# A change to a kernel

A Trainium2 kernel in raw Bass. Each change is traced through the code before it is run; then its result is given, and at the end why.

## The inputs

From the reference program:

~~~python
D_MODEL = 1024
BATCH = 1
SEQ = 512
DEPTH = 2
MLSTM_HEADS = 4
MLSTM_DH = 64
MLSTM_CHUNK = 64
CONV_K = 4
HGRN_HEADS = 4
HGRN_DK = 64
HGRN_DV = 64
HGRN_CHUNK = 32
SWA_Q_HEADS = 8
SWA_KV_HEADS = 2
SWA_DH = 64
WINDOW = 128
ROPE_THETA = 500000.0
ROT_DIM = SWA_DH // 4
D_FF = 4 * D_MODEL
PLE_DIM = 256
EPS = 1e-6
MLSTM_W = MLSTM_HEADS * MLSTM_DH
HGRN_KW = HGRN_HEADS * HGRN_DK
HGRN_VW = HGRN_HEADS * HGRN_DV
SWA_QW = SWA_Q_HEADS * SWA_DH
SWA_KVW = SWA_KV_HEADS * SWA_DH
MIX_W = MLSTM_W + HGRN_VW + SWA_QW
IN_SPLITS = (MLSTM_W, MLSTM_W, MLSTM_W, MLSTM_W, MLSTM_HEADS, MLSTM_HEADS,
             HGRN_KW, HGRN_KW, HGRN_VW, HGRN_VW, SWA_QW, SWA_KVW, SWA_KVW)
IN_W = 4 * MLSTM_W + 2 * MLSTM_HEADS + 2 * HGRN_KW + 2 * HGRN_VW + SWA_QW + 2 * SWA_KVW
N_MEM = 256
HEAD_DIM = 64
ROT_DIM_2 = HEAD_DIM // 4
NEG_INF = -1e30
N_MIXERS = 3
A_HEADS = D_MODEL // HEAD_DIM
A_WIDTH = A_HEADS * HEAD_DIM
A_PATTERNS = ((128, 1), (512, 4), (2048, 16))
A_BLOCK = 64
def setup_inputs(seed=0):
    out = dict(first_inputs(seed))
    for name, value in second_inputs(seed + 1).items():
        if name != "x":
            out[name + "_2"] = value
    return out
def setup_inputs(seed=0):
    import zlib
    import numpy as np
    out = dict(_drawn_inputs(seed))
    spreads = {}
    factors = {'mlstm_conv_b': 6.901,
     'mlstm_norm_g': 3.26,
     'hgrn_lb_logits': 8.0,
     'hgrn_norm_g': 3.203,
     'swa_q_norm_g': 8.0,
     'swa_k_norm_g': 8.0,
     'swa_sinks': 47.648,
     'ple_norm_g': 7.457,
     'ple_post_norm_g': 2.795,
     'b_lam_q1_2': 64.0,
     'b_lam_k1_2': 64.0,
     'b_lam_q2_2': 200.0,
     'b_lam_k2_2': 8.0,
     'b_sub_g_2': 15.405,
     'mix_pre_g_2': 2.777,
     'mix_post_g_2': 3.032,
     'mem_pre_g_2': 3.566,
     'mem_post_g_2': 3.25,
     'ffn_post_g_2': 3.587}
    for name, (base, spread) in spreads.items():
        noise = np.random.default_rng([zlib.crc32(name.encode()), seed]).standard_normal(out[name].shape)
        drawn = base * np.exp(spread * noise) if base else spread * noise
        out[name] = jnp.asarray(drawn.astype(out[name].dtype))
    for name, factor in factors.items():
        out[name] = (out[name] * factor).astype(out[name].dtype)
    return out
~~~

## The kernel

This version passes the check below. Parts that the changes do not touch are left out, as marked.

~~~python
from contextlib import ExitStack
import numpy as np
import concourse.bass as bass
from concourse import mybir
F32 = mybir.dt.float32
F32R = mybir.dt.float32r
I32 = mybir.dt.int32
U8 = mybir.dt.uint8
ALU = mybir.AluOpType
ACT = mybir.ActivationFunctionType
P = 128
S = 512
ST = S // P
D = 1024
DT = D // P
# ... lines 16 to 19 left out
LAYERS = 2
# ... lines 21 to 23 left out
SLOTS = 4
# ... lines 25 to 72 left out
def constants():
# ... lines 74 to 88 left out
    count = (abs(delta) <= 64) * 1 + ((delta % 4 == 0) & (abs(delta) <= 256)) + ((delta % 16 == 0) & (abs(delta) <= 1024))
# ... lines 90 to 100 left out
class Counts:
# ... lines 102 to 105 left out
    def count(self, sem, more=1):
        n = self.n[sem.name] = self.n.get(sem.name, 0) + more
        per = self.per.get(sem.name, 0) if self.reg is not None else 0
        return self.reg * per + n if per else n
# ... lines 110 to 115 left out
    def add(self, sem, more):
# ... lines 117 to 138 left out
def build(nc, dram, out):
    ctx = ExitStack()
    with ctx:
        sem = lambda name: ctx.enter_context(nc.semaphore(name))
# ... lines 143 to 151 left out
        KB = 1024
        x = place("x", [P, DT, S])
        at_a, at_b = region(32 * KB), region(32 * KB)
        a_op = (place("a_hi", [P, DT, S], F32R, at_a), place("a_lo", [P, DT, S], F32R, at_a + 16 * KB))
# ... lines 156 to 189 left out
        root_cols = der[:, 58:62]
# ... lines 191 to 225 left out
        bank = [ctx.enter_context(nc.psum_tensor(f"bank{i}", [P, S], F32)) for i in range(8)]
        SUM_BANK, X_SUM_BANK = 2, 5
# ... lines 228 to 230 left out
        def unit_bank(u):
            return G_BANK[(u + (2 if u >= BLOCK_2 else 1)) % 4]
        loaded, vec_loaded, stored = sem("loaded"), sem("vec_loaded"), sem("stored")
        x_landed = [sem(f"x_landed{k}") for k in range(DT)]
        w_landed = [sem(f"w_landed{i}") for i in range(SLOTS)]
        w_hi_ready, w_lo_ready, unit_done, bank_free = sem("w_hi_ready"), sem("w_lo_ready"), sem("unit_done"), sem("bank_free")
        x_ready, a_hi_ready, a_ready = sem("x_ready"), sem("a_hi_ready"), sem("a_ready")
        h_hi_ready, h_ready = sem("h_hi_ready"), sem("h_ready")
        act_made, f_ready, y_zero = sem("act_made"), sem("f_ready"), sem("y_zero")
        sq_ready, sq_added, sum_ready, root_ready, recip_ready = (
            sem("sq_ready"), sem("sq_added"), sem("sum_ready"), sem("root_ready"), sem("recip_ready"))
        y_squared, x_squared, r_spread = sem("y_squared"), sem("x_squared"), sem("r_spread")
# ... lines 243 to 245 left out
        y_scaled, x_finished = sem("y_scaled"), sem("x_finished")
# ... lines 247 to 275 left out
        def col(name, layer=0, k=0):
            base, width = VCOL[name]
            return vec[:, base + layer * width + k:base + layer * width + k + 1]
# ... lines 279 to 310 left out
        def _(sp):
# ... lines 312 to 318 left out
            def load_rest():
# ... lines 320 to 322 left out
                sp.dma_start(mem[:, :, :], dram["mem"].rearrange("p (a b) -> p a b", a=DT)).then_inc(mem_first_landed, 16)
            for u, (at, kt) in enumerate(STREAM):
                if u >= SLOTS:
                    sp.wait_ge(unit_done, u - SLOTS + 1)
                if kt:
                    sp.dma_start(w_raw[:, u % SLOTS, 0:kt * P], dram["weights"][at, :, 0:kt * P]).then_inc(w_landed[u % SLOTS], 16)
                else:
                    sp.dma_start(w_raw[:, u % SLOTS, :].rearrange("p (n c) -> p n c", n=4),
                                 dram["weights"][at:at + 4, :, 0:2 * P].rearrange("n p c -> p n c")).then_inc(w_landed[u % SLOTS], 16)
# ... lines 332 to 335 left out
            for k in range(DT):
                if k % 2 == 0:
                    sp.wait_ge(x_ready, X_TILES - DT + k // 2 + 1)
                else:
                    sp.wait_ge(x_finished, k // 2 + 1)
                sp.dma_start(out[:, k * S:(k + 1) * S], x[:, k, :]).then_inc(stored, 16)
            sp.wait_ge(stored, 16 * DT)
        @block.tensor
        def _(pe):
            c = Counts(pe)
            mm = pe.matmul
            def unit(op, kt=8, cols=S, ready=None):
                u = c.unit
                pe.wait_ge(w_lo_ready, c.by_unit(u + 1))
                if c.begun(u - 3):
                    pe.wait_ge(bank_free, c.by_unit(u - 3))
                for k in range(kt):
                    if ready is not None:
                        pe.wait_ge(ready, c.count(ready))
                    last = products(u, k, op, kt, cols)
                last.then_inc(unit_done, 1)
# ... lines 357 to 365 left out
            def pair(op, ready, cols=S, at=(None, None), behind=None):
                u = c.unit
                pe.wait_ge(w_lo_ready, u + 2)
                if at[0] is not None and u > 0:
                    pe.wait_ge(bank_free, u)
                elif u - 2 > 0:
                    pe.wait_ge(bank_free, u - 2)
                for k in range(8):
                    pe.wait_ge(ready, c.count(ready))
                    last = products(u, k, op, 8, cols, at=at[0])
                    if k == 7:
                        last.then_inc(unit_done, 1)
                    last = products(u + 1, k, op, 8, cols, at=at[1])
                    if k == 7:
                        last.then_inc(unit_done, 1)
# ... lines 381 to 390 left out
            def y_columns():
                pe.wait_ge(sq_added, c.count(sq_added, 7))
                pe.wait_ge(root_ready, c.groups)
                column_sums(SUM_BANK, sq_sum, True, False)
                pe.wait_ge(y_squared, c.count(y_squared))
                column_sums(SUM_BANK, y[:, 18, :], False, True)
                spread_root(SUM_BANK)
            def x_columns(k):
                for j in ((k - 1,) if 0 < k < 7 else (6, 7) if k == 7 else ()):
                    pe.wait_ge(x_squared, c.count(x_squared))
                    column_sums(X_SUM_BANK, y[:, 8 + j, :], j == 0, j == 7)
            def spread_root(b):
                pe.wait_ge(recip_ready, c.groups)
                for tb in range(ST):
                    last = mm(bank[b][:, qs(tb)], root_cols[:, tb:tb + 1].broadcast_to([P, P]), ident, start=True, stop=True)
                last.then_inc(r_spread, 1)
            def sum_squares(cols=S):
                pe.wait_ge(sq_added, c.count(sq_added, 8))
                if c.groups > 0:
                    pe.wait_ge(root_ready, c.groups)
# ... lines 411 to 413 left out
            def memory():
                pe.wait_ge(lam_made, c.count(lam_made))
                mm(bank[7][:, 0:2], ones.broadcast_to([P, P]), lam_e, start=True, stop=True).then_inc(lam_summed, 1)
            def mix1(l):
# ... lines 418 to 420 left out
                def half():
                    u, h = c.unit, turn_of["half"]
                    n = u - first
                    if h == 0:
                        pe.wait_ge(w_lo_ready, u + 1)
                        if n >= 7:
                            pe.wait_ge(bank_free, u - 1)
                        elif n >= 5:
                            pe.wait_ge(bank_free, first + 4)
                        elif u - 3 > 0:
                            pe.wait_ge(bank_free, u - 3)
                    for k in range(4 * h, 4 * h + 4):
                        last = products(u, k, a, 8, S, at=bank_in(first, u))
                    if h:
                        last.then_inc(unit_done, 1)
# ... lines 436 to 445 left out
                def prepare():
                    pe.wait_ge(gates_made, l + 1)
                    pe.wait_ge(bank_free, first + 5)
                    pe.wait_ge(root_ready, c.groups)
# ... lines 450 to 556 left out
                def window_scores(s):
                    n, j, q = 16 * l + s, s // 4, s % 4
                    if s == 0:
                        pe.wait_ge(g_roped, 5 * (l + 1))
                        pe.wait_ge(h_taken, 32 * (l + 1))
                        pe.wait_ge(bank_free, first + WIN_T)
# ... lines 563 to 590 left out
                def out_begun(tiles):
# ... lines 592 to 595 left out
                    for k in tiles:
                        pe.wait_ge(h_ready, c.count(h_ready))
                        for v_ in range(2):
                            last = products(u + v_, k, operands(1, l)[1], 8, S, order=OUT_ORDER)
                            if k == OUT_ORDER[-1]:
                                last.then_inc(unit_done, 1)
# ... lines 602 to 716 left out
            def ffn1(l):
                a, h = operands(1, l)
                def chunk(first=False):
                    if first:
                        pe.wait_ge(e_taken, 8 * l + 4)
                        pair(a, a_ready)
                        pe.wait_ge(e_taken, 8 * (l + 1))
                        unit(a)
                        sum_squares()
                    for j in range(3 if first else 0, 8):
                        unit(a)
                    for j in range(8):
                        unit(h, ready=h_ready if j == 0 else None)
# ... lines 730 to 733 left out
            def proj(l):
                base = c.unit
                pe.wait_ge(p_ready, c.count(p_ready, 2))
                for part in range(2):
                    u = c.unit
                    pe.wait_ge(w_lo_ready, u + 1)
                    for j in range(4):
                        if part == 0:
                            pe.wait_ge(bank_free, u - 3 + j)
# ... lines 743 to 753 left out
                        last.then_inc(e_made if j < 3 else unit_done, 1)
# ... lines 755 to 763 left out
            def fused(l):
# ... lines 765 to 767 left out
                def half(h):
                    u = c.unit
                    if h == 0:
                        pe.wait_ge(w_lo_ready, u + 1)
                        pe.wait_ge(bank_free, first if u == first + 2 else u - 1)
                    for k in range(4 * h, 4 * h + 4):
                        last = products(u, k, a, 8, S, at=pair_bank(first, u))
                    if h:
                        last.then_inc(unit_done, 1)
# ... lines 777 to 780 left out
                def score(p, q):
                    n = steps + 4 * p + q
                    if q == 0:
                        pe.wait_ge(f_roped, 2 * (pairs + p + 1))
                        if p == 0:
                            pe.wait_ge(bank_free, first + 3)
# ... lines 787 to 815 left out
                def rotate(r, k):
                    pe.wait_ge(bank_free, first + 3 * r + k + 1)
# ... lines 818 to 824 left out
                def values(r):
                    pe.wait_ge(bank_free, first + 3 * r + 3)
# ... lines 827 to 832 left out
                def out_begun(tiles):
                    for k in tiles:
                        u = c.unit
                        if k == 0:
                            pe.wait_ge(w_lo_ready, u + 2)
                            pe.wait_ge(bank_free, first + 3 * PAIRS)
                            if diff:
                                pe.wait_ge(n_applied, 6)
                        pe.wait_ge(h_ready, c.count(h_ready))
                        last = products(u, k, a, 8, S, at=W_BANK[0])
                        if k == 7:
                            last.then_inc(unit_done, 1)
                        last = products(u + 1, k, a, 8, S, at=W_BANK[1])
                        if k == 7:
                            last.then_inc(unit_done, 1)
                            c.unit += 2
                def norm_sums(tiles):
                    pe.wait_ge(n_squared, tiles[-1] + 1)
# ... lines 851 to 854 left out
                def norm_spread(p):
                    pe.wait_ge(n_recip_made, 1 if p < 6 else 2)
                    if p == 0:
                        pe.wait_ge(bank_free, first + 3 * PAIRS)
# ... lines 859 to 943 left out
            def cross(l):
                a, h = operands(2, l)
                first, heads = c.unit, C_HEADS * l
                def half(k0):
                    u = c.unit
                    if k0 == 0:
                        pe.wait_ge(w_lo_ready, u + 1)
                        pe.wait_ge(bank_free, first if u == first + 2 else u - 1)
                    for k in range(k0, k0 + 4):
                        last = products(u, k, a, 8, S, at=pair_bank(first, u))
                    if k0:
                        last.then_inc(unit_done, 1)
                        c.unit += 1
                def values(i):
                    if i == 0:
                        pe.wait_ge(bank_free, first)
# ... lines 960 to 963 left out
                def scores(n):
                    pe.wait_ge(bank_free, first + max(2 * n + 2, 3))
                    if n == 0:
                        pe.wait_ge(root_ready, c.groups)
# ... lines 968 to 994 left out
                def out_begun(tiles):
                    for k in tiles:
                        u = c.unit
                        if k == 0:
                            pe.wait_ge(w_lo_ready, u + 2)
                            pe.wait_ge(bank_free, first + 8)
                        pe.wait_ge(h_ready, c.count(h_ready))
                        last = products(u, k, h, 8, S, at=W_BANK[0])
                        if k == 7:
                            last.then_inc(unit_done, 1)
                        last = products(u + 1, k, h, 8, S, at=W_BANK[1])
                        if k == 7:
                            last.then_inc(unit_done, 1)
# ... lines 1008 to 1043 left out
            def ffn2(l):
                a, h = operands(2, l)
                def chunk(tiles, first=False):
                    if first:
                        pair(a, a_ready, behind=x_columns)
                        unit(a)
                        spread_root(X_SUM_BANK)
                    for _ in range(3 if first else 0, 2 * tiles):
                        unit(a)
                    unit(h, kt=tiles, ready=h_ready)
                    for _ in range(7):
                        unit(h, kt=tiles)
# ... lines 1056 to 1071 left out
        def _(act):
# ... lines 1073 to 1075 left out
            def split_hi():
# ... lines 1077 to 1079 left out
                act.wait_ge(w_landed[u % SLOTS], c.by_unit(16 * (u // SLOTS + 1), 4))
                if c.begun(u - SLOTS + 1):
                    act.wait_ge(unit_done, c.by_unit(u - SLOTS + 1))
                f(w_hi[:, u % SLOTS, 0:widths[u]], w_raw[:, u % SLOTS, 0:widths[u]], ACT.Copy).then_inc(w_hi_ready, 1)
                c.next += 1
            def step(work=None):
                if work is not None:
                    work(c.unit)
                if c.next < c.unit + SLOTS:
                    split_hi()
                c.unit += 1
# ... lines 1091 to 1100 left out
            def root_of_columns(b):
                act.wait_ge(sum_ready, c.count(sum_ready))
                act.wait_ge(recip_ready, c.groups)
                c.groups += 1
                f(root_cols, bank[b][:, 0:ST], ACT.Sqrt, bias=eps, scale=1.0 / D).then_inc(root_ready, 1)
# ... lines 1106 to 1109 left out
            def taken(u):
                act.wait_ge(bank_free, c.by_unit(u + 1))
            def square(src, cols=S):
# ... lines 1113 to 1115 left out
                f(sq[:, n % 2, 0:cols], src, ACT.Square).then_inc(sq_ready, 1)
                c.squares += 1
            def root_of_mean(cols=S):
                act.wait_ge(sum_ready, c.count(sum_ready))
                if c.groups > 0:
                    act.wait_ge(recip_ready, c.groups)
                c.groups += 1
                f(root[:, 0:cols], bank[SUM_BANK][:, 0:cols], ACT.Sqrt, bias=eps, scale=1.0 / D).then_inc(root_ready, 1)
            def round_x(dst, k, gain, squared=True):
                act.wait_ge(x_ready, c.count(x_ready))
                f(dst[0][:, k, :], x[:, k, :], ACT.Copy, scale=gain).then_inc(a_hi_ready, 1)
                if squared:
                    square(x[:, k, :])
            def load(l):
                act.wait_ge(vec_loaded, 16)
                act.wait_ge(lam_made, c.count(lam_made))
                load_sqrt()
                for k in range(DT):
                    act.wait_ge(x_landed[k], 16)
                    f(a_op[0][:, k, :], x[:, k, :], ACT.Copy, scale=col("in_g", 0, k)).then_inc(a_hi_ready, 1)
# ... lines 1136 to 1151 left out
            def tables(stack):
                act.wait_ge(angles_made, c.count(angles_made))
                f(sin_t[:, :], ang[stack - 1][:, 0, :], ACT.Sin)
                f(cos_t[:, :], ang[stack - 1][:, 2, :], ACT.Sin, bias=half_pi, scale=-1.0)
            def mix1(l):
                first = c.unit
                def finish(n):
                    act.wait_ge(bank_free, first + n + 1)
# ... lines 1160 to 1227 left out
                def squares(tiles, srcs):
                    for t, src in zip(tiles, srcs):
                        f(y[:, t, :], src, ACT.Square).then_inc(g_sq, 1)
# ... lines 1231 to 1392 left out
            def out1(l):
# ... lines 1394 to 1396 left out
                act.wait_ge(ple_landed, c.count(ple_landed, 16))
                for k in range(2):
                    f(p_hi[:, k, :], ple[:, k, :], ACT.Copy).then_inc(p_hi_ready, 1)
                for k in range(8):
                    step(lambda u: round_x(a, k, col("mlp_g", l, k)))
# ... lines 1402 to 1411 left out
            def ffn1(l):
                a, h = operands(1, l)
                def chunk(first=False, last=False):
                    for j in range(8):
                        def hidden(u):
                            taken(u)
                            f(y[:, 20 + j % 2, :], y[:, 16 + j % 2, :], ACT.Square)
                            f(h[0][:, j, :], y[:, 16 + j % 2, :], ACT.Square).then_inc(h_hi_ready, 1)
                        step(hidden)
                        if first and j == 2:
                            root_of_mean()
                    for k in range(8):
                        step((lambda u: round_x(a, k, col("ple_g", l, k))) if last else None)
                ahead(c.unit + 3)
                chunk(first=True)
                with c.loop(FFN1_CHUNKS - 2, {}, 16):
                    chunk()
                if l == 1:
                    tables(2)
                chunk(last=True)
            def gate(l):
                h = operands(1, l)[1]
                ahead(c.unit + 3)
                root_of_mean()
                for k in range(8):
                    def sigmoid(u):
                        taken(u)
                        f(y[:, k, :], y[:, k, :], ACT.Sigmoid).then_inc(act_made, 1)
                    step(sigmoid)
                    if k > 1:
                        round_x(h, k - 2, next_gain(l, k - 2))
                load_sqrt()
                for k in (6, 7):
                    round_x(h, k, next_gain(l, k))
            def next_gain(l, k):
                return col("in_g", l + 1, k) if l + 1 < LAYERS else col("mix_pre", 0, k)
            def out2(l, mixed=False):
# ... lines 1449 to 1459 stand in the diff
                            f(b_op[0][:, j, 0:MEM], mem[:, j, :], ACT.Copy, scale=col("mem_kv", l, j)).then_inc(h_hi_ready, 1)
                    step(squares)
            def post(name):
                root_of_columns(SUM_BANK)
                for k in range(8):
                    if name is not None:
                        round_x(a_op, k, col(name[0], name[1], k), squared=False)
                        f(y[:, 8 + k, :], x[:, k, :], ACT.Square).then_inc(x_squared, 1)
            def ahead(limit):
                for _ in range(c.next, limit + 1):
                    split_hi()
            def fused(l):
                first, pairs, steps = c.unit, PAIRS * l, 4 * PAIRS * l
                diff = l == 1
# ... lines 1474 to 1491 left out
                def out_rounded(tiles):
                    for k in tiles:
# ... lines 1494 to 1497 left out
                        if k == 0:
                            act.wait_ge(unit_done, first + 3 * PAIRS)
                        round_o(a_op, k)
                def norm_square(p):
                    act.wait_ge(n_clamped, p + 1)
                    f(y[:, 16 + p, :], y[:, 16 + p, :], ACT.Square, scale=2.0 ** -32).then_inc(n_squared, 1)
# ... lines 1504 to 1605 left out
            def ffn2(l):
                h = operands(2, l)[1]
                split_and_root(X_SUM_BANK)
                def chunk(tiles, last=False):
                    for j in range(tiles):
                        def silu(u):
                            taken(u)
                            f(y[:, 19, :], y[:, 16, :], ACT.Silu).then_inc(act_made, 1)
                        def hidden(u):
                            act.wait_ge(f_ready, c.count(f_ready))
                            f(h[0][:, j, :], y[:, 20 + j % 2, :], ACT.Copy).then_inc(h_hi_ready, 1)
                        step(silu)
                        step(hidden)
                    if last:
                        load_sqrt()
                    for k in range(8):
                        def squares(u):
                            taken(u)
                            if k < 7:
                                square(y[:, k, :])
                            else:
                                f(y[:, 18, :], y[:, 7, :], ACT.Square).then_inc(y_squared, 1)
                        step(squares if last else None)
                chunk(8)
                chunk(8)
                chunk(6, last=True)
                post(("mix_pre", l + 1) if l + 1 < LAYERS else None)
            load(0)
            for l in range(LAYERS):
# ... lines 1635 to 1639 left out
            for l in range(LAYERS):
                fused(l)
                out2(l, mixed=True)
                kv(l)
                cross(l)
                out2(l)
                post(("ffn_pre", l))
                ffn2(l)
        @block.vector
        def _(dve):
            c = Counts(dve)
            tt, ts, stt = dve.tensor_tensor, dve.tensor_scalar, dve.scalar_tensor_tensor
            widths = [(kt or 8) * P for _, kt in STREAM]
            def split_lo():
                u = c.next
                if u == UNITS:
                    return
                dve.wait_ge(w_hi_ready, c.by_unit(u + 1))
# ... lines 1658 to 1668 stand in the diff
                for _ in range(c.next, limit + 1):
                    split_lo()
            def split_and_recip(dst, columns=None):
                split_lo()
                if columns is None:
                    recip(dst)
                else:
                    recip_of_columns(dst, columns)
                split_lo()
            def recip_of_columns(dst=None, b=None):
                dve.wait_ge(root_ready, c.count(root_ready))
                dve.reciprocal(root_cols, root_cols).then_inc(recip_ready, 1)
                dve.wait_ge(r_spread, c.count(r_spread))
                if dst is not None:
                    dve.tensor_copy(dst[:, :], bank[b][:, :])
                    dve.drain()
            def recip(dst, cols=S):
                dve.wait_ge(root_ready, c.count(root_ready))
                dve.reciprocal(dst[:, 0:cols], root[:, 0:cols]).then_inc(recip_ready, 1)
                dve.drain()
            def lo_x(dst, k, gain):
                dve.wait_ge(a_hi_ready, c.count(a_hi_ready))
                stt(dst[1][:, k, :], x[:, k, :], gain, f32(dst[0][:, k, :]), ALU.mult, ALU.subtract).then_inc(a_ready, 1)
            def lo_h(h, k, src):
                dve.wait_ge(h_hi_ready, c.count(h_hi_ready))
                tt(h[1][:, k, :], src, f32(h[0][:, k, :]), ALU.subtract).then_inc(h_ready, 1)
            def next_gain(l, k):
                return col("in_g", l + 1, k) if l + 1 < LAYERS else col("mix_pre", 0, k)
            def load(l):
# ... lines 1698 to 1704 left out
                tt(lb[:, 0:2], vec[:, b + 2:b + 4], vec[:, b:b + 2], ALU.subtract)
                b = VCOL["sinks"][0]
                ts(sinks_n[:, :], vec[:, b:b + 8 * LAYERS], -1.0, None, ALU.mult)
                for l in range(LAYERS):
# ... lines 1709 to 1711 left out
                tt(lam_e, vec[:, b:b + 2], vec[:, b + 2:b + 4], ALU.mult)
                dve.drain().then_inc(lam_made, 1)
                tables(1)
                for k in range(DT):
                    lo_x(a_op, k, col("in_g", 0, k))
                    if k == 1:
                        split_lo()
                        split_lo()
            def memory():
                dve.wait_ge(lam_exp, 2)
                ts(lam, lam_e[:, 0:1], lam_e[:, 1:2], float(0.8 - 0.6 * np.exp(-0.3)), ALU.subtract, ALU.add)
                dve.wait_ge(loaded, 48)
                dve.tensor_copy(level[:, :, :].rearrange("p a b -> p (a b)"), o[:, 6:8, :].rearrange("p a b -> p (a b)"))
            def tables(stack):
# ... lines 1726 to 1729 left out
                ts(r, t, col("inv_freq"), None, ALU.mult)
                dve.drain()
                ts(t, r, float(1 / _TWO_PI), MAGIC, ALU.mult, ALU.add)
# ... lines 1733 to 1735 left out
                for part in (C1, C2, C3):
                    stt(r, t, -part, r, ALU.mult, ALU.add)
# ... lines 1738 to 1740 left out
                stt(n, r, -1.0, r, ALU.mult, ALU.max)
                dve.drain().then_inc(angles_made, 1)
            def mix1(l):
                first, made = c.unit, WIN_T * l
                def evict(n):
                    u = c.unit
                    dve.wait_ge(unit_done, u + 1)
                    tt(y[:, n, :], bank[bank_in(first, u)][:, :], r_x[:, :], ALU.mult).then_inc(bank_free, 1)
                    c.unit += 1
# ... lines 1750 to 1782 left out
                def block(i):
# ... lines 1784 to 1789 left out
                    for e in range(2):
                        w = m_w[l][i % 2][:, e, j * P:]
                        dve.wait_ge(m_scored, 2 * (8 * l + i) + e + 1)
                        stt(w, bank[2 + e][:, j * P:], 0.125, w, ALU.mult, ALU.mult).then_inc(m_s_made, 1)
# ... lines 1794 to 1819 left out
                def level_queries(lev):
# ... lines 1821 to 1824 left out
                    tt(q_, q_, y[:, T_HQ:T_HQ + 2, :], ALU.mult).then_inc(h_ops_made, 1)
# ... lines 1826 to 1842 left out
                def apply_memory(j):
                    dve.wait_ge(g_spread, 9 * l + j + 1)
                    t = o[:, j, :]
                    stt(t, bank[7 - j][:, :], col("m_g", l, j), t, ALU.mult, ALU.mult).then_inc(g_applied, 1)
                def apply_window(j):
                    dve.wait_ge(g_spread, 9 * l + 2 + j + 1)
                    t = y[:, (T_SQ, T_SQ + 1, T_SQ + 2, T_SQ + 3, T_SK)[j], :]
                    stt(t, bank[7][:, :], col("q_g", l) if j < 4 else col("k_g", l), t, ALU.mult, ALU.mult).then_inc(g_applied, 1)
                def apply_levels(j):
# ... lines 1852 to 1854 left out
                    stt(t, bank[score_banks(l, 15)[j]][:, :], col("h_g", l, j), t, ALU.mult, ALU.mult).then_inc(g_applied, 1)
                def rope_sin(j):
# ... lines 1857 to 1859 left out
                    tt(r_t1[:, j % 2, :], bank[6][:, :], sin_t[:, :], ALU.mult).then_inc(g_sin, 1)
                def rope_add(j):
# ... lines 1862 to 1864 left out
                    tt(t, t, r_t1[:, j % 2, :], ALU.add).then_inc(g_roped, 1)
# ... lines 1866 to 1997 left out
            def add_to_x(k, final):
                def work(u, b):
                    tt(x[:, k, :], x[:, k, :], b[:, :], ALU.add).then_inc(bank_free, 1)
                    if final is not None:
                        dve.drain().then_inc(x_ready, 1)
                        lo_x(final[0], k, final[1])
                return work
            def out1(l):
# ... lines 2006 to 2008 left out
                for k in range(2):
                    dve.wait_ge(p_hi_ready, c.count(p_hi_ready))
                    tt(p_lo[:, k, :], ple[:, k, :], f32(p_hi[:, k, :]), ALU.subtract).then_inc(p_ready, 1)
                for k in range(8):
                    step(add_to_x(k, (a, col("mlp_g", l, k))))
            def proj(l):
                base = c.unit
                ahead(base + 3)
                for part in range(2):
                    for j in range(4):
                        if j < 3:
                            dve.wait_ge(e_made, c.count(e_made))
                        else:
                            dve.wait_ge(unit_done, c.unit + 1)
                        b = 5 + j if part == 1 and j < 3 else unit_bank(base + j if part == 0 else base)
                        dve.tensor_copy(y[:, 8 + 4 * part + j, :], bank[b][:, :]).then_inc(e_taken, 1)
                    dve.drain().then_inc(bank_free, 1)
# ... lines 2026 to 2028 left out
            def ffn1(l):
                a, h = operands(1, l)
                def chunk(first=False, last=False):
                    for j in range(8):
                        def hidden(u, b):
                            stt(y[:, 16 + j % 2, :], b[:, :], 0.0, r_x[:, :], ALU.max, ALU.mult).then_inc(bank_free, 1)
                            lo_h(h, j, y[:, 20 + j % 2, :])
                        step(hidden)
                        if first and j == 2:
                            recip(r_post)
                    for k in range(8):
                        step(add_to_x(k, (a, col("ple_g", l, k)) if last else None))
                        if first:
                            e = y[:, 8 + k, :]
                            stt(e, e, col("post_g", l, k), r_post[:, :], ALU.mult, ALU.mult)
                ahead(c.unit + 3)
                chunk(first=True)
                with c.loop(FFN1_CHUNKS - 2, {h_hi_ready: 8}, 16):
                    chunk()
                if l == 1:
                    tables(2)
                chunk(last=True)
            def gate(l):
                h = operands(1, l)[1]
                def combine(k):
                    e = y[:, 8 + k, :]
                    dve.wait_ge(act_made, c.since(act_made, k + 1))
                    tt(e, e, y[:, k, :], ALU.mult)
                    dve.drain()
                    tt(x[:, k, :], x[:, k, :], e, ALU.add).then_inc(x_ready, 1)
                ahead(c.unit + 3)
                recip(r_x)
                for k in range(8):
                    def gated(u, b):
                        tt(y[:, k, :], b[:, :], r_x[:, :], ALU.mult).then_inc(bank_free, 1)
                        if k:
                            combine(k - 1)
                    step(gated)
                    if k > 1:
                        lo_x(h, k - 2, next_gain(l, k - 2))
                combine(7)
# ... lines 2070 to 2089 stand in the diff
                            ALU.mult, ALU.subtract).then_inc(h_ready, 1)
            def ahead(limit):
                for _ in range(c.next, limit + 1):
                    split_lo()
            def fused(l):
                first, pairs, steps = c.unit, PAIRS * l, 4 * PAIRS * l
                diff = l == 1
                def evict(r, k):
                    u = c.unit
                    dve.wait_ge(unit_done, u + 1)
                    b, t = bank[pair_bank(first, u)], y[:, 8 * k + r, :]
                    if k == 0:
                        stt(t, b[:, :], 0.125, r_x[:, :], ALU.mult, ALU.mult).then_inc(bank_free, 1)
                    else:
                        tt(t, b[:, :], r_x[:, :], ALU.mult).then_inc(bank_free, 1)
                    c.unit += 1
                def maxima(p, q):
                    n = steps + 4 * p + q
                    for e in range(2):
# ... lines 2109 to 2113 left out
                        else:
                            dve.tensor_tensor_reduce(out=b, in0=b, in1=dil[:, 384 - P * q:896 - P * q], scale=-1.0, scalar=3e38,
                                                     op0=ALU.add, op1=ALU.min, accum_out=s).then_inc(f_max, 1)
                def normalise(p, q):
# ... lines 2118 to 2121 left out
                    dve.reciprocal(d, d)
                    dve.drain()
                    p0, p1 = prob[:, i % 4, :], prob[:, i % 4 + 1, :]
                    if diff:
                        ts(p1, p1, d[:, 1:2], lam, ALU.mult, ALU.mult)
                        dve.drain()
                        stt(p0, p0, d[:, 0:1], p1, ALU.mult, ALU.subtract).then_inc(f_norm, 1)
# ... lines 2129 to 2134 left out
                def rope_sin(r, k):
                    dve.wait_ge(f_rot, 2 * (pairs + r) + k + 1)
                    tt(f_t[:, k, :], bank[F_R][:, :], sin_t[:, :], ALU.mult).then_inc(f_sin, 1)
                def rope_add(r, k):
# ... lines 2139 to 2141 left out
                    tt(t, t, f_t[:, k, :], ALU.add).then_inc(f_roped, 1)
# ... lines 2143 to 2145 left out
                def norm_recip(i, at, columns):
# ... lines 2147 to 2149 left out
                    dve.reciprocal(r, r)
                    ts(kept, bank[F_R][:, 0:columns], 2.0 ** 64, scale, ALU.is_lt, ALU.mult)
                    dve.drain()
                    tt(r, r, kept, ALU.mult)
                    dve.drain().then_inc(n_recip_made, 1)
                def norm_applied(p):
                    dve.wait_ge(n_spread, p + 1)
                    b = W_BANK[p % 2] if p < 6 else (F_R, F_T[0])[p - 6]
                    stt(o[:, p, :], bank[b][:, :], col("sub_g"), o[:, p, :], ALU.mult, ALU.mult).then_inc(n_applied, 1)
                def out_low(tiles):
                    for k in tiles:
                        lo_h(a_op, k, o[:, k, :])
# ... lines 2162 to 2175 left out
                for r in range(1, PAIRS + 1):
# ... lines 2177 to 2179 left out
                    if l == 0 and r == 1:
                        dve.wait_ge(dil_landed, c.count(dil_landed, 16))
# ... lines 2182 to 2234 left out
            def kv(l):
                def scaled(u, b):
                    t = c.pick(u - first, 4)
                    tt(kv_y[:, t, :], b[:, 0:MEM], r_mem[:, :], ALU.mult).then_inc(bank_free, 1)
                first = c.unit
                recip(r_post)
                def post_scaled(k):
                    stt(y[:, k, :], y[:, k, :], col("mix_post", l, k), r_post[:, :], ALU.mult, ALU.mult).then_inc(y_scaled, 1)
                post_scaled(0)
                post_scaled(1)
                for k in range(8):
                    dve.wait_ge(unit_done, c.unit + 1)
                    scaled(c.unit, bank[unit_bank(c.unit)])
                    if k + 2 < 8:
                        post_scaled(k + 2)
                    if c.next < c.unit + SLOTS:
                        split_lo()
                    c.unit += 1
                    if k:
                        lo_x(a_op, k - 1, col("mem_pre", l, k - 1))
                lo_x(a_op, 7, col("mem_pre", l, 7))
                with c.loop(2, {}, 4):
                    for _ in range(4):
                        step(scaled)
            def cross(l):
                first, heads = c.unit, C_HEADS * l
                h = operands(2, l)[1]
                def evict(k):
                    u = c.unit
                    dve.wait_ge(unit_done, u + 1)
                    stt(y[:, k, :], bank[pair_bank(first, u)][:, :], 0.0625, r_x[:, :], ALU.mult, ALU.mult).then_inc(bank_free, 1)
                    c.unit += 1
# ... lines 2267 to 2272 left out
                def normalise(n):
                    for p in range(2):
# ... lines 2275 to 2277 left out
                        dve.reciprocal(d, d)
# ... lines 2279 to 2288 left out
                evict(0)
                evict(1)
                ahead(first + 4)
                evict(2)
# ... lines 2293 to 2296 left out
                evict(3)
# ... lines 2298 to 2300 left out
                evict(4)
                ahead(first + 8)
                low(0)
                evict(5)
                ahead(first + 9)
                low(1)
                maxima(2)
                normalise(2)
                evict(6)
                ahead(first + 10)
                evict(7)
                ahead(first + 11)
                low(2)
                maxima(3)
                normalise(3)
                low(3)
            def ffn2(l):
# ... lines 2318 to 2324 stand in the diff
                        def up(u, b):
                            tt(y[:, 17, :], b[:, :], r_x[:, :], ALU.mult).then_inc(bank_free, 1)
                            dve.drain()
                            dve.wait_ge(act_made, c.count(act_made))
                            tt(y[:, 20 + j % 2, :], y[:, 17, :], y[:, 19, :], ALU.mult).then_inc(f_ready, 1)
                            lo_h(h, j, y[:, 20 + j % 2, :])
# ... lines 2331 to 2341 stand in the diff
                out1(l)
                proj(l)
                ffn1(l)
                gate(l)
            for l in range(LAYERS):
                fused(l)
                out2(l, mixed=True)
# ... lines 2349 to 2355 stand in the diff
            c = Counts(pool)
            def add_squares(cols=S, tiles=8):
                for k in range(tiles):
                    n = c.squares
                    pool.wait_ge(sq_ready, c.count(sq_ready))
                    s = sq[:, n % 2, 0:cols]
                    if k == 0:
                        if c.groups > 0:
                            pool.wait_ge(sum_ready, c.groups)
                        pool.tensor_copy(sq_sum[:, 0:cols], s).then_inc(sq_added, 1)
                    else:
                        pool.tensor_tensor(sq_sum[:, 0:cols], sq_sum[:, 0:cols], s, ALU.add).then_inc(sq_added, 1)
                    pool.drain()
                    c.squares += 1
                c.groups += 1
            def add_scaled(stride=1):
                for k in range(0, DT, stride):
                    pool.wait_ge(y_scaled, c.count(y_scaled, stride) - stride + 1)
                    pool.tensor_tensor(x[:, k, :], x[:, k, :], y[:, k, :], ALU.add).then_inc(x_ready, 1)
# ... lines 2375 to 2395 left out
                if l == 1:
                    pool.dma_start(pos_i[1][:, :], dram["positions_2"].partition_broadcast(P)).then_inc(pos_landed, 16)
                add_squares()
            def fused(l):
                for r in range(PAIRS):
                    for k in range(2):
                        pool.wait_ge(f_rot, 2 * (PAIRS * l + r) + k + 1)
                        t = y[:, 8 * k + r, :]
                        pool.tensor_tensor(t, t, cos_t[:, :], ALU.mult).then_inc(f_cos, 1)
            def out2(l):
                pool.wait_ge(f_taken, PAIRS * (l + 1))
                pool.dma_start(mem[:, :, :], dram["mem"].rearrange("p (a b) -> p a b", a=DT)).then_inc(mem_landed, 16)
                add_squares()
                add_scaled()
                add_squares()
# ... lines 2411 to 2425 stand in the diff
            for l in range(LAYERS):
                mix1(l)
                out1(l)
                add_squares()
                add_squares()
                add_squares()
            pool.wait_ge(x_ready, DT * 3 * LAYERS)
            pool.dma_start(dil[:, :], dram["c_dilated"]).then_inc(dil_landed, 16)
            for l in range(LAYERS):
                fused(l)
                out2(l)
                xo(l)
                ffn2(l)
def tiles(a):
    f, s = a.shape
# ... lines 2441 to 2447 left out
def pack_weights(i):
    out = []
    cols = np.array(win_columns())
    for l in range(LAYERS):
# ... lines 2452 to 2457 left out
    for l in range(LAYERS):
# ... lines 2459 to 2468 left out
def pack_vectors(i):
# ... lines 2470 to 2474 left out
    for l in range(LAYERS):
        put("b_in", l, np.where(cols >= 0, i["b_in"][l][np.maximum(cols, 0)], np.float32(0)).reshape(-1, P).T)
        for name, src in (("in_g", "in_norm_g"), ("mlp_g", "mlp_norm_g"), ("ple_g", "ple_norm_g"), ("post_g", "ple_post_norm_g"),
                          ("conv_b", "mlstm_conv_b"), ("m_g", "mlstm_norm_g"), ("h_g", "hgrn_norm_g"),
                          ("lb_logit", "hgrn_lb_logits"), ("mix_pre", "mix_pre_g_2"), ("mix_post", "mix_post_g_2"),
                          ("mem_pre", "mem_pre_g_2"), ("mem_kv", "mem_kv_g_2"), ("mem_post", "mem_post_g_2"),
                          ("ffn_pre", "ffn_pre_g_2"), ("ffn_post", "ffn_post_g_2")):
# ... lines 2482 to 2495 left out
def kernel(**inputs):
# ... lines 2497 to 2499 left out
    arrays = dict(constants(), weights=pack_weights(i), vec=pack_vectors(i), x=tiles(i["x"][0].T), mem=tiles(i["mem_2"][0].T),
                  ple=np.stack([tiles(i["p"][l, 0].T) for l in range(LAYERS)]),
# ... lines 2502 to 2510 left out
~~~

## The check

Each version is built for the chip and then run in the instruction-level simulator with its race detector on. The run must end, and the outputs must be finite and agree with the reference within bounds. A version can fail by a data race, a semaphore race, a deadlock, NaN or inf, wrong values, a read of memory that it has not written, or a refusal by the build. The simulator fills memory that was never written with NaN and refuses most reads of bytes that still belong to an earlier tile.

## Change 1, to the kernel above

~~~diff
--- before.py
+++ after.py
@@ -1449,11 +1449,12 @@
                 load_sqrt()
                 for k in range(8):
                     def squares(u):
-                        taken(u)
                         if mixed or k < 7:
+                            taken(u)
                             square(y[:, k, :])
                         else:
-                            f(y[:, 18, :], y[:, 7, :], ACT.Square).then_inc(y_squared, 1)
+                            act.wait_ge(unit_done, u + 1)
+                            f(y[:, 18, :], bank[unit_bank(u)][:, :], ACT.Square).then_inc(y_squared, 1)
                         if mixed and k == 4:
                             act.wait_ge(mem_landed, 16 * (l + 1))
                         for j in ((2 * k - 8, 2 * k - 7) if mixed and k >= 4 else ()):
@@ -1658,11 +1659,11 @@
                 w = slice(0, widths[u])
                 tt(w_lo[:, u % SLOTS, w], w_raw[:, u % SLOTS, w], f32(w_hi[:, u % SLOTS, w]), ALU.subtract).then_inc(w_lo_ready, 1)
                 c.next += 1
-            def step(work):
+            def step(work, split=True):
                 u = c.unit
                 dve.wait_ge(unit_done, c.by_unit(u + 1))
                 work(u, bank[unit_bank(u)])
-                if c.next < u + SLOTS:
+                if split and c.next < u + SLOTS:
                     split_lo()
                 c.unit += 1
             def ahead(limit):
@@ -2070,20 +2071,35 @@
                 lo_x(h, 6, next_gain(l, 6))
                 lo_x(h, 7, next_gain(l, 7))
                 c.add(act_made, 8)
-            def post(name, l, gain):
-                recip_of_columns()
+            def post(name, l, gain, split=False):
+                def scaled(k):
+                    return stt(y[:, k, :], y[:, k, :], col(name, l, k), bank[SUM_BANK][:, :], ALU.mult, ALU.mult)
+                dve.wait_ge(root_ready, c.count(root_ready))
+                dve.reciprocal(root_cols, root_cols).then_inc(recip_ready, 1)
+                if split:
+                    split_lo()
+                dve.wait_ge(r_spread, c.count(r_spread))
+                if gain is None:
+                    for k in range(8):
+                        scaled(k).then_inc(y_scaled, 1)
+                        if k % 2 == 1:
+                            dve.drain()
+                            tt(x[:, k, :], x[:, k, :], y[:, k, :], ALU.add).then_inc(x_finished, 1)
+                    return
+                scaled(0)
                 for k in range(8):
-                    stt(y[:, k, :], y[:, k, :], col(name, l, k), bank[SUM_BANK][:, :], ALU.mult, ALU.mult).then_inc(y_scaled, 1)
-                    if gain is None and k % 2 == 1:
-                        dve.drain()
-                        tt(x[:, k, :], x[:, k, :], y[:, k, :], ALU.add).then_inc(x_finished, 1)
-                    if gain is not None and k >= 3:
-                        lo_x(a_op, k - 3, col(gain[0], gain[1], k - 3))
-                for k in range(5, 8) if gain is not None else ():
+                    dve.drain()
+                    tt(x[:, k, :], x[:, k, :], y[:, k, :], ALU.add).then_inc(x_ready, 1)
+                    if k + 1 < 8:
+                        scaled(k + 1)
                     lo_x(a_op, k, col(gain[0], gain[1], k))
             def out2(l, mixed=False):
                 for k in range(8):
-                    step(lambda u, b: dve.tensor_copy(y[:, k, :], b[:, :]).then_inc(bank_free, 1))
+                    def evict(u, b):
+                        if not mixed and k == 7:
+                            dve.wait_ge(y_squared, 2 * l + 1)
+                        dve.tensor_copy(y[:, k, :], b[:, :]).then_inc(bank_free, 1)
+                    step(evict, split=mixed or k < 7)
                     for j in ((2 * k - 8, 2 * k - 7) if mixed and k >= 4 else ()):
                         dve.wait_ge(h_hi_ready, c.count(h_hi_ready))
                         stt(b_op[1][:, j, 0:MEM], mem[:, j, :], col("mem_kv", l, j), f32(b_op[0][:, j, 0:MEM]),
@@ -2318,7 +2334,7 @@
                 h = operands(2, l)[1]
                 split_and_recip(r_x, X_SUM_BANK)
                 dve.wait_ge(y_zero, c.count(y_zero))
-                def chunk(tiles):
+                def chunk(tiles, last=False):
                     for j in range(tiles):
                         def gate_(u, b):
                             tt(y[:, 16, :], b[:, :], r_x[:, :], ALU.mult).then_inc(bank_free, 1)
@@ -2331,11 +2347,12 @@
                         step(gate_)
                         step(up)
                     for k in range(8):
-                        step(lambda u, b: tt(y[:, k, :], y[:, k, :], b[:, :], ALU.add).then_inc(bank_free, 1))
+                        step(lambda u, b: tt(y[:, k, :], y[:, k, :], b[:, :], ALU.add).then_inc(bank_free, 1),
+                             split=not last or k < 7)
                 chunk(8)
                 chunk(8)
-                chunk(6)
-                post("ffn_post", l, ("mix_pre", l + 1) if l + 1 < LAYERS else None)
+                chunk(6, last=True)
+                post("ffn_post", l, ("mix_pre", l + 1) if l + 1 < LAYERS else None, split=l + 1 < LAYERS)
             load(0)
             for l in range(LAYERS):
                 mix1(l)
@@ -2349,7 +2366,7 @@
                 kv(l)
                 cross(l)
                 out2(l)
-                post("mem_post", l, ("ffn_pre", l))
+                post("mem_post", l, ("ffn_pre", l), split=True)
                 ffn2(l)
         @block.gpsimd
         def _(pool):
@@ -2411,15 +2428,13 @@
             def xo(l):
                 add_squares(tiles=7)
                 c.groups += 1
-                add_scaled()
-                pool.drain()
+                pool.wait_ge(x_ready, DT * (3 * LAYERS + 3 * l + 2))
                 pool.memset(y[:, 0:8, :], 0.0)
                 pool.drain().then_inc(y_zero, 1)
             def ffn2(l):
                 add_squares(tiles=7)
                 if l + 1 < LAYERS:
                     c.groups += 1
-                    add_scaled()
                 else:
                     add_scaled(2)
             load(0)
~~~

### Trace

1. The hunks, in order.
- ScalarE `out2.squares`: for plain `k == 7`, `taken(u)` becomes `act.wait_ge(unit_done, u + 1)`; the Square reads `bank[unit_bank(u)]` instead of `y[:, 7, :]`.
- VectorE `step`: new flag `split` gates `split_lo()`.
- VectorE `post`: inlines the reciprocal, adds one optional `split_lo()`; with a gain it adds into `x` itself, increments `x_ready`, and no longer increments `y_scaled`.
- VectorE `out2`: `evict` waits `y_squared >= 2l + 1` at plain `k == 7`; that step does not split.
- VectorE `ffn2`: the last step of the last chunk does not split; `post` splits when `l + 1 < LAYERS`.
- `post("mem_post", ...)` gets `split=True`.
- GpSimd `xo`: `add_scaled()` and `pool.drain()` become a wait on `x_ready` before `memset(y[:, 0:8, :])`.
- GpSimd `ffn2`: `add_scaled()` is dropped for `l = 0`.

2. Hunks 1 and 4: can ScalarE and VectorE read the unit's bank together? The Trainium skill, "PSUM — Partial Sum Buffer", states that two engines in one bank and quadrant collide even when both only read. ScalarE reads after `unit_done >= u + 1`. VectorE copies after `y_squared >= 2l + 1`. Increments of `y_squared`, all on ScalarE: `out2(0)` gives 1, `ffn2(0)` 2, `out2(1)` 3, `ffn2(1)` 4; mixed calls give none. The waits 1 and 3 match the Square's own increment. `bank_free` rises on the copy, so a later matmul into that bank follows both reads. ScalarE may read PSUM in fp32, and `y[:, 18, :]` keeps its writer. The pair is ordered.

3. Does the removed `taken(u)` cover another access? It ordered the read of `y[:, 7, :]`, which is gone. It also showed ScalarE VectorE's progress: `taken` at `k = 6` covers every VectorE instruction up to the copy into `y[:, 6, :]`. `split_hi` waits on `w_landed` and `unit_done` only. Nothing printed leaned on the wait.

4. A cycle? `r_spread` needs `recip_ready`, `root_ready`, `sum_ready` and `y_squared`; `y_squared` now needs only `unit_done`. VectorE runs copy 7, then waits `root_ready`; none of these needs the deferred split unless TensorE starts a unit before `y_columns`. The skipped split is unit `u + 3` (`c.next < u + SLOTS`), and the TensorE order around `y_columns` is in lines left out. After `post`, `split_and_recip` issues two more, so the sequence and count of `w_lo_ready` are unchanged.

5. The deferred split in `ffn2`. For `l = 0` it is skipped at `k = 7` and issued in `post`, before any `x_ready`, so the weights of unit `u + 3` arrive ahead of the `a_ready` waits. For `l = 1` `split=False`; at the last unit `u = UNITS - 1`, `c.next` already equals `UNITS` and `split_lo` returns at once, so nothing is lost. Closed.

6. VectorE `post` with a gain, by hand. `scaled(0)`; `k = 0`: drain, `x0 += y0` with `x_ready`, `scaled(1)`, `lo_x(0)` waits `a_hi_ready`. ScalarE `round_x` waits `x_ready`, writes `a_op[0][:, 0, :]`, increments `a_hi_ready`. `lo_x` then reads `x[:, 0, :]`, ordered behind the add through that chain. `k = 4`: the drain orders `scaled(4)` before the add. `k = 7`: no further `scaled`, `lo_x(7)`. Eight `a_ready` increments, as before. `scaled(0)` reads `y0` after copy 0, ordered through `square`, `sq_added` and `r_spread`. `scaled(7)` has several drains behind copy 7. `SUM_BANK` is read after `r_spread`, and the last read `scaled(7)` precedes the drain and `x_ready` for tile 7.

7. Totals of `x_ready`. First stack: `out1` 8, last `ffn1` chunk 8, `gate` 8 per layer, 48 in all, agreeing with `DT * 3 * LAYERS`. Second stack: GpSimd `out2(0)` gives 49–56, `post(mem_post, 0)` 57–64, `post(ffn_post, 0)` 65–72, GpSimd `out2(1)` 73–80, `post(mem_post, 1)` 81–88, `add_scaled(2)` 89–92. The `xo` wait is `8 * (6 + 2) = 64` for `l = 0` and `8 * (6 + 5) = 88` for `l = 1`. Both land on the last add of `post`, the last reader of `y[:, 7, :]`, so the memset follows the reads. The total of 92 is unchanged, so the SyncE store waits keep their meaning. Producers alternate between engines, but each block depends on the earlier one through `a_ready` and the units.

8. `y_scaled`: do increments and GpSimd's counter still agree? VectorE increments: `kv(0)` 1–8, `kv(1)` 9–16, final `post` 17–24. GpSimd counts only in `add_scaled`: `out2(0)` waits 1–8, `out2(1)` waits 9–16, `add_scaled(2)` counts 18, 20, 22, 24 and waits 17, 19, 21, 23, the tiles 0, 2, 4, 6. Producer and consumer blocks were removed in pairs; the numbers match.

9. Waits lost with the removed `add_scaled` blocks. GpSimd loses the `y_scaled` waits and one drain. In `xo` the `x_ready` wait replaces them, and `add_squares` ends in its own drain. In `ffn2(0)` the next GpSimd instruction is in `fused(1)`: it waits `f_rot`, which descends from `a_ready` and so from VectorE's adds, before touching `y[:, 8 * k + r, :]`. No gap.

10. Ownership of `x` and `y[:, 0:8, :]` moves to VectorE. The previous writer of `x` is GpSimd `out2`, whose `x_ready` ScalarE awaited, reaching VectorE by `a_hi_ready`. ScalarE's Squares of `x` into `y[:, 8 + k, :]` from the previous `post` finish before `x_squared`, long before the next add. In `ffn2`, ScalarE's Square of `y[:, 7, :]` precedes `y_squared`, then `r_spread`, then `scaled(7)`. In the mixed `out2`, GpSimd's `add_scaled` is unchanged. After `post(ffn_post, 0)`, `fused.evict` overwrites `y[:, r, :]` on VectorE behind `unit_done`, which depends on `a_ready` from after the adds.

11. One reader lost an ordering: `sq_sum` and `root_cols`. The reciprocal keeps its waits and position exactly as in `recip_of_columns()` with `dst=None`. The inserted `split_lo` waits `w_hi_ready`; ScalarE's `step` at `k = 7` issues that `split_hi` after the Square and before `root_of_columns`, so it is already due. Its own waits are `w_landed` and `unit_done`, both reachable. Values: the bank holds the same fp32 numbers that the copy gave, and the add is the same fp32 add on another engine.

12. Weighing. No certain fault appeared. The riskiest new access is ScalarE's read of `bank[unit_bank(u)]` beside VectorE's copy, closed by `dve.wait_ge(y_squared, 2 * l + 1)`; next is the memset of `y[:, 0:8, :]`, closed by the wait at 64 and 88. What remains possible is a race or stall in unprinted TensorE lines. The version is expected to pass.

Verdict before the run: it passes the check (chance of passing: 80 in 100).

### Result

The version passed the check. It also gave the right result on a Trainium2 chip.

## Why change 1 passed

A near version failed with a data race:

~~~text
PsumBankConflict: PSUM bank conflict (core 0): Activation READ(bank4) and the earlier DVE READ(bank4) both use PSUM bank 4, partitions 0-31, and nothing orders them: the earlier instruction is DVE instruction #1706 and engine Activation is only synchronized with DVE instructions through #1704.
Prior Instruction I-22499 : DVE TensorCopy wait:S[unit_done]>=274 out=[dt.float32@y_57_set+3584:[[12288, 128], [1, 512]]] in=[dt.float32@bank4_set:[[512, 128], [1, 512]]]  update:S[bank_free]++1
[cut]
~~~

From that version to this one:

~~~diff
--- before.py
+++ after.py
@@ -2096,5 +2096,9 @@
             def out2(l, mixed=False):
                 for k in range(8):
-                    step(lambda u, b: dve.tensor_copy(y[:, k, :], b[:, :]).then_inc(bank_free, 1), split=mixed or k < 7)
+                    def evict(u, b):
+                        if not mixed and k == 7:
+                            dve.wait_ge(y_squared, 2 * l + 1)
+                        dve.tensor_copy(y[:, k, :], b[:, :]).then_inc(bank_free, 1)
+                    step(evict, split=mixed or k < 7)
                     for j in ((2 * k - 8, 2 * k - 7) if mixed and k >= 4 else ()):
                         dve.wait_ge(h_hi_ready, c.count(h_hi_ready))
~~~

The change makes ScalarE read the last unit's bank directly: `f(y[:, 18, :], bank[unit_bank(u)][:, :], ACT.Square)` after only `act.wait_ge(unit_done, u + 1)`. VectorE's copy out of that bank is released by the same `unit_done` value, so without more the two engines read one bank together. The deciding rule is in the Trainium skill, "PSUM — Partial Sum Buffer": two engines in one bank and quadrant collide even when both only read, and colliding reads can return wrong data. In the earlier kernel `taken(u)` and the SBUF source `y[:, 7, :]` kept ScalarE off the bank.

`dve.wait_ge(y_squared, 2 * l + 1)` keeps it right. `y_squared` rises once in plain `out2` and once in `ffn2` per layer, so the values 1 and 3 are the Square's own increments, and the copy follows it. `bank_free` still rises on the copy, after both reads.

The near version lacks that wait. Its message names I-22499, a DVE TensorCopy from bank4 with `unit_done>=274` and `bank_free` incremented, against an Activation read of bank4. The copy's output offset 3584 is 7 × 512, so it is the copy into `y[:, 7, :]`, and the new Square is the printed ScalarE read of that unit's bank. ScalarE is synchronized only through #1704, which fits its last `taken`, at `k = 6`; the copy is #1706. No run of the near version on a chip is shown.

The trace in hindsight. Step 2 decided it: it cited the read-against-read collision rule, counted `y_squared` as 1 to 4, and matched the waits 1 and 3. The opening words of step 11, that a reader lost an ordering on `sq_sum` and `root_cols`, are false: the diff leaves the waits on both as they were, and the step itself goes on to say so for the reciprocal. The counts in steps 7 and 8 recount the same: 64, 88 and 92 for `x_ready`; 17, 19, 21, 23 for `y_scaled`. Steps 4, 5 and 11 rested on left-out lines: TensorE's order around `y_columns`, the value of `c.next` at the last unit, and the unit that ScalarE's `split_hi` at `k = 7` serves. Step 7's count of 8 for GpSimd `out2` and step 8's count of 8 for `kv` used printed lines. The pass settles step 12's doubt about a stall or race in unprinted TensorE lines for this run.

To carry over. When a ScalarE read is moved from an SBUF copy to the PSUM bank that VectorE also evacuates, check that a semaphore orders the two reads, since both waiting on the matmul's completion does not. Count that semaphore's increments per layer against the wait value.
